# A change to a kernel

A Trainium2 kernel in raw Bass. Each change is traced through the code before it is run; then its result is given, and at the end why.

## The inputs

From the reference program:

~~~python
D_MODEL = 1024
BATCH = 1
SEQ = 1024
DEPTH = 2
GRID_W = 64
CTX_LEN = 256
RET_HEADS = 8
RET_DK = 64
RET_DV = 64
QK_WIDTH = RET_HEADS * RET_DK
RET_WIDTH = RET_HEADS * RET_DV
CONV_CH = 512
CONV_WIDTH = 31
MIX_WIDTH = RET_WIDTH + CONV_CH
D_FF = 4 * D_MODEL
CHUNK = 128
ROPE_BASE = 10000.0
LN_EPS = 1e-5
DEEPNORM_ALPHA = (2 * DEPTH) ** 0.25
DEEPNORM_BETA = (8 * DEPTH) ** -0.25
Q_OFF = 0
K_OFF = Q_OFF + QK_WIDTH
V_OFF = K_OFF + QK_WIDTH
G_OFF = V_OFF + RET_WIDTH
A_OFF = G_OFF + RET_WIDTH
B_OFF = A_OFF + CONV_CH
IN_WIDTH = B_OFF + CONV_CH
kernel_name = 'hybrid_retention_conformer_dit'
_drawn_inputs = setup_inputs
def setup_inputs(seed: int = 0) -> dict:
    key = jax.random.key(seed)
    ks = jax.random.split(key, 22)
    f32 = jnp.float32
    def nrm(k, shape, s):
        return jax.random.normal(k, shape, f32) * s
    base_rate = jnp.log(-jnp.log1p(-(2.0 ** (-5.0 - jnp.arange(RET_HEADS, dtype=f32)))))
    v_scale = jnp.ones((IN_WIDTH,), f32).at[V_OFF:G_OFF].set(DEEPNORM_BETA)
    return {
        'x': nrm(ks[0], (BATCH, SEQ, D_MODEL), 1.0),
        'c': nrm(ks[1], (BATCH, D_MODEL), 1.0),
        'ctx': nrm(ks[2], (BATCH, CTX_LEN, D_MODEL), 1.0),
        'c_ctx': nrm(ks[3], (D_MODEL,), 1.0),
        'w_ada': nrm(ks[4], (DEPTH, D_MODEL, 6 * D_MODEL), 0.5 * D_MODEL ** -0.5),
        'b_ada': nrm(ks[5], (DEPTH, 6 * D_MODEL), 0.01),
        'w_in': nrm(ks[6], (DEPTH, D_MODEL, IN_WIDTH), D_MODEL ** -0.5) * v_scale,
        'ret_log_rate_fwd': base_rate + nrm(ks[7], (DEPTH, RET_HEADS), 0.1),
        'ret_log_rate_bwd': base_rate + nrm(ks[8], (DEPTH, RET_HEADS), 0.1),
        'ret_gn_w': 1.0 + nrm(ks[9], (DEPTH, RET_WIDTH), 0.02),
        'ret_gn_b': nrm(ks[10], (DEPTH, RET_WIDTH), 0.02),
        'conv_w': nrm(ks[11], (DEPTH, CONV_WIDTH, CONV_CH), CONV_WIDTH ** -0.5),
        'conv_b': nrm(ks[12], (DEPTH, CONV_CH), 0.02),
        'conv_ln_w': 1.0 + nrm(ks[13], (DEPTH, CONV_CH), 0.02),
        'conv_ln_b': nrm(ks[14], (DEPTH, CONV_CH), 0.02),
        'w_out': nrm(ks[15], (DEPTH, MIX_WIDTH, D_MODEL), DEEPNORM_BETA * MIX_WIDTH ** -0.5),
        'ln1_w': 1.0 + nrm(ks[16], (DEPTH, D_MODEL), 0.02),
        'ln1_b': nrm(ks[17], (DEPTH, D_MODEL), 0.02),
        'w_ff1': nrm(ks[18], (DEPTH, D_MODEL, D_FF), D_MODEL ** -0.5),
        'w_ff2': nrm(ks[19], (DEPTH, D_FF, D_MODEL), DEEPNORM_BETA * D_FF ** -0.5),
        'ln2_w': 1.0 + nrm(ks[20], (DEPTH, D_MODEL), 0.02),
        'ln2_b': nrm(ks[21], (DEPTH, D_MODEL), 0.02),
    }
def setup_inputs(seed=0):
    import zlib
    import numpy as np
    out = dict(_drawn_inputs(seed))
    spreads = {}
    factors = {'b_ada': 6.312,
     'ret_log_rate_fwd': 22.648,
     'ret_log_rate_bwd': 22.712,
     'ret_gn_w': 41.925,
     'ret_gn_b': 41.938,
     'conv_b': 8.0,
     'conv_ln_w': 34.129,
     'conv_ln_b': 34.402}
    for name, (base, spread) in spreads.items():
        noise = np.random.default_rng([zlib.crc32(name.encode()), seed]).standard_normal(out[name].shape)
        drawn = base * np.exp(spread * noise) if base else spread * noise
        out[name] = jnp.asarray(drawn.astype(out[name].dtype))
    for name, factor in factors.items():
        out[name] = (out[name] * factor).astype(out[name].dtype)
    return out
~~~

## The kernel

This version passes the check below. Parts that the changes do not touch are left out, as marked.

~~~python
from contextlib import ExitStack
import numpy as np
import concourse.bass as bass
from concourse import mybir
from concourse.alu_op_type import AluOpType as ALU
F32 = mybir.dt.float32
F32R = mybir.dt.float32r
ACT = mybir.ActivationFunctionType
AX = mybir.AxisListType
P = 128
D = 1024
KT = D // P
DEPTH = 2
CTX_TILES, LAT_TILES = 2, 8
NT = CTX_TILES + LAT_TILES
NTOK = NT * P
HEADS, DK = 8, 64
PAIRS = HEADS // 2
CONV = 512
TAPS = 31
REACH = TAPS // 2
# ... lines 22 to 28 left out
BLK = 256
# ... lines 30 to 40 left out
UNIT_OF = {group: sum(2 if kind == "AB" else 4 for kind, _ in GROUPS[:i]) for i, group in enumerate(GROUPS)}
PROJ_BANKS = 3
# ... lines 43 to 46 left out
def conv_chain(layer):
    lat = len(chunks_of(layer)) - 2
    return [(tap, r) for r in (*range(lat, lat + 2), *range(lat)) for tap in range(TAPS)]
def mix_in_plan(layer):
    tiles = tiles_of(layer)
    runs = len(chunks_of(layer))
    steps = []
    for kind, i in GROUPS:
        if kind == "AB":
            steps += [(half, i, r) for r in range(runs) for half in "BA"]
        else:
            steps += [(kind, i, t) for t in range(NT)]
    def last_step(u):
        group = max((g for g in GROUPS if UNIT_OF[g] <= u), key=UNIT_OF.get)
        kind = group[0] if group[0] == "Q" else "BA"[u - UNIT_OF[group]]
        return max(n for n, st in enumerate(steps) if st[:2] == (kind, group[1]))
    loads = [(u, 0 if u < RING else last_step(u - RING)) for u in range(4, IN_UNITS + 4)]
# ... lines 64 to 74 stand in the diff
                if loads and loads[0][1] <= n:
                    plan.append(("load", loads.pop(0)[0]))
        if consumed and pieces:
            plan.append(("ada_load", *pieces[0]))
            consumed = False
# ... lines 80 to 120 stand in the diff
            ct, a = taps.pop(0)
            b = a
            while b < len(chain) and room > 0:
                room -= P * chunks_of(layer)[chain[b][1]][1] // 2
                b += 1
            plan.append(("taps", ct, a, b))
# ... lines 127 to 148 left out
    dist = i[None, :] - i[:, None]
    cols = np.stack([-(i + 1), -(P - i), -(P - 1 - i), -i], axis=1)
# ... lines 151 to 161 left out
def layer_counts(l):
    n = len(tiles_of(l))
    runs = len(chunks_of(l))
# ... lines 165 to 167 left out
    each = {
        1: "kdec_done mask_arg mask_exp zero_set",
        2: "dec_op one_added",
        n: "scaled cvt_done cnorm cn_var cn_pow conv_aff gn_cent gn_var gn_pow gn_norm mix_a mix_b mixtr_done "
           "cn_shift mix_hi mix_lo silu_g sq_done ln_var ln_pow ln_shift ln_act ln1_done ln2_var ln2_pow ln2_shift "
           "ln2_act ln2_done",
        n // 2: "ln_x ln_own ln2_x ln2_own",
# ... lines 175 to 189 stand in the diff
    for name in "y_done y_gated y_read".split():
# ... lines 191 to 196 stand in the diff
    es = ExitStack()
    with es:
# ... lines 199 to 206 left out
        cv_d = nc.dram_tensor("conv_columns", (DEPTH, 4, P, NTOK), F32, kind="Internal").ap()
        x_d = nc.dram_tensor("residual_rows", (LAT_TILES * P, D), F32, kind="Internal").ap()
# ... lines 209 to 218 left out
        KEEP, Y_SIZE = 656, 6400
        WORK = KEEP + NT * D + Y_SIZE
        work = sb("work", [P, WORK])
        def carver(at, limit):
            state = [at]
            def take(*shape):
# ... lines 225 to 228 left out
                if len(shape) == 2:
                    piece = piece.rearrange("p (a b) -> p a b", b=shape[1])
                elif len(shape) == 3:
                    piece = piece.rearrange("p (a b c) -> p a b c", b=shape[1], c=shape[2])
                return piece
            return take
        keep = carver(0, KEEP)
        ident = keep(P)
        expo = keep(4)
        neg_half = keep(16)
        decay = keep(2, HEADS)
# ... lines 240 to 246 stand in the diff
        bn = keep(2, 12)
        mv = keep(2, 2)
        rs = keep(2, 1)
        shift = keep(2, 1)
        cond = keep(KT, 2)
        cond_s = keep(KT, 2)
        gstat = keep(2, 3 * HEADS)
        XA = KEEP
# ... lines 255 to 281 stand in the diff
        gate_row = y(2, 512)
        g_in = y(2, 512)
# ... lines 284 to 293 left out
        H_AT = X_WORDS + 2 * W_WORDS
        ada_half = [plain[:, at + SLOTS:at + H_WORDS] for at in (H_AT, H_AT + H_WORDS)]
# ... lines 296 to 303 stand in the diff
        const_in, half_set = sem("const_in"), sem("half_set")
        cond_in, cond_ready = sem("cond_in"), sem("cond_ready")
# ... lines 306 to 311 left out
        counts, pairs = layer_counts(0)
        S = {name: sem(name) for name in counts}
# ... lines 314 to 321 left out
        BEFORE = [counted_before(l) for l in range(DEPTH)]
        PLANS = [mix_in_plan(l) for l in range(DEPTH)]
# ... lines 324 to 416 left out
        def project(pe, l, u0, t, out_ps, first_tile, last_tile, done, part=slice(0, 512)):
# ... lines 418 to 474 left out
        def ln_source_ready(eng, l, which, t_last):
# ... lines 476 to 479 left out
            else:
                eng.wait_ge(x_in[[CTX_TILES - 1, CTX_TILES + 3, NT - 1].index(t_last)], 16)
        def conv_ranges(l):
            lat = 2 * REACH + CTX_TILES * P
            runs = [(CTX_TILES * P, 512, lat), (CTX_TILES * P + 512, 512, lat + 512)]
            return ([(0, CTX_TILES * P, 0)] if l < DEPTH - 1 else []) + runs
        def has_query(l, t):
            return t in tiles_of(l)
        def queries_before(l, q):
            return sum(has_query(l, i % NT) for i in range(q))
# ... lines 490 to 495 stand in the diff
            sp.dma_start(ident, const_cols[:, 0:P]).then_inc(const_in, 16)
# ... lines 497 to 532 left out
            for l in range(DEPTH):
# ... lines 534 to 550 left out
                steps, plan = PLANS[l]
                q = 0
                R = len(conv_ranges(l))
                for a in plan:
                    if a[0] == "evac" and steps[a[1]][0] == "Q":
                        _, p, t = steps[a[1]]
                        if has_query(l, t):
                            sp.wait_ge(S["evac_q"], s0["evac_q"] + queries_before(l, q) + 1)
# ... lines 559 to 574 stand in the diff
                        ada_stored(a[1])
                        ada_bias_load(a[1])
                if l == 0:
                    ada_stored(ADA_OWN[-1] + 1)
# ... lines 579 to 585 stand in the diff
                    if j >= 2:
                        sp.wait_ge(S["z_read"], s0["z_read"] + j - 1)
                    if l:
                        src = x_d[(t - CTX_TILES) * P:(t - CTX_TILES + 1) * P, :]
                    elif t < CTX_TILES:
                        src = ctx[0, t * P:(t + 1) * P, :]
                    else:
                        src = x[0, (t - CTX_TILES) * P:(t - CTX_TILES + 1) * P, :]
                    sp.dma_start(X[:, t, :], src).then_inc(S["res_in"][j % 2], 16)
# ... lines 595 to 651 left out
        def _(pe):
# ... lines 653 to 673 left out
            for l in range(DEPTH):
# ... lines 675 to 709 left out
                for a in plan:
                    if a[0] == "proj":
# ... lines 712 to 715 left out
                        if steps[j][0] == "Q" and has_query(l, steps[j][2]):
                            pe.wait_ge(S["evac_q"], s0["evac_q"] + queries_before(l, qn[j + 1]))
                        elif steps[j][0] == "Q":
                            pe.wait_ge(S["v_ready"], s0["v_ready"] + qn[j + 1])
                        elif steps[j][0] == "B":
                            pe.wait_ge(S["sig_done"], s0["sig_done"] + bs[j + 1])
                        else:
                            pe.wait_ge(S["glu_done"], s0["glu_done"] + as_[j + 1])
# ... lines 724 to 755 stand in the diff
                        if k == 0:
# ... lines 757 to 759 left out
                ps_c, ps_z, ps_m = banks[4:6], banks[2:4], banks[0:2]
                for st in range(n + 3):
                    if st < n:
# ... lines 763 to 765 left out
                        elif st == 0:
                            pe.wait_ge(S["evac_q"], s0["evac_q"] + n * PAIRS)
# ... lines 768 to 774 stand in the diff
                        mm.then_inc(S["cvt_done"], 1)
# ... lines 776 to 868 left out
        def _(act):
# ... lines 870 to 891 left out
            for l in range(DEPTH):
# ... lines 893 to 913 left out
                for a in plan:
                    if a[0] == "load":
                        load(l, a[1])
                    elif a[0] == "ada_load":
                        _, s, k = a
                        act.wait_ge(ada_used, KT * s + k)
                        ada_piece_load(s, k)
                    elif a[0] == "masks":
                        act.wait_ge(S["small_in"], s0["small_in"] + (96 if l else 32))
                        nc.scalar.activation(decay, decay, ACT.Exp).then_inc(S["dec_op"], 1)
                        act.wait_ge(S["dec_op"], s0["dec_op"] + 1)
                        act.wait_ge(const_in, 32)
                        nc.scalar.activation(q_dec[:, :, 0], decay[:, 0, :], ACT.Exp, scale=expo[:, 0:1])
# ... lines 927 to 935 stand in the diff
                    elif a[0] == "evac":
                        i = a[1]
                        kind, p, t = steps[i]
                        ps = ps_proj[i % PROJ_BANKS]
                        if kind == "A":
                            continue
                        act.wait_ge(S["proj_done"], s0["proj_done"] + i + 1)
                        if kind == "B":
# ... lines 944 to 946 left out
                            nc.scalar.activation(sig[:, 0:w], ps[:, 0:w], ACT.Sigmoid).then_inc(S["sig_done"], 1)
                        else:
# ... lines 949 to 961 stand in the diff
                                    act.wait_ge(S["g_st"][q % 2], s0["g_st"] + 16 * (stored // 2))
                                nc.scalar.activation(g_out[:, q % 2, :], ps[:, 3 * P:4 * P], ACT.Copy).then_inc(S["evac_q"], 1)
                    elif a[0] == "post":
                        i = a[1]
# ... lines 966 to 998 stand in the diff
                        act.wait_ge(S["g_in"][st % 2], s0["g_in"] + 16 * (st // 2 + 1))
# ... lines 1000 to 1005 left out
                        nc.scalar.activation(X[:, T[st], 512:D], banks[4 + st % 2][:, :], ACT.Identity,
                                             bias=shift[:, st % 2, :], scale=rs[:, st % 2, :]).then_inc(S["cnorm"], 1)
# ... lines 1008 to 1080 left out
        def _(pool):
# ... lines 1082 to 1085 left out
            for l in range(DEPTH):
                s0, T = BEFORE[l], tiles_of(l)
                n = len(T)
                for u in range(2 if l else 0, 4):
                    split_low(pool, l, u)
# ... lines 1091 to 1097 stand in the diff
                    if a[0] == "load":
                        split_low(pool, l, a[1])
                    elif a[0] == "evac" and steps[a[1]][0] == "Q":
                        _, p, t = steps[a[1]]
                        if q == 0:
                            pool.wait_ge(S["rope_in"], s0["rope_in"] + 32)
                            pool.wait_ge(S["kdec_done"], s0["kdec_done"] + 1)
                        pool.wait_ge(S["qk_ready"], s0["qk_ready"] + q + 1)
                        if q >= 2:
                            pool.wait_ge(S["u_done"], s0["u_done"] + q - 1)
                        src = qk_raw[:, q % 2, :].rearrange("p (h f e) -> p h f e", h=4, e=2)
                        dst = qk_rot[:, q % 2, :].rearrange("p (h f e) -> p h f e", h=4, e=2)
                        tmp = rot_tmp.rearrange("p (h f e) -> p h f e", h=4, e=2)
                        if not has_query(l, t):
                            src, dst, tmp = (piece[:, 2:] for piece in (src, dst, tmp))
                        half = [P, 4 if has_query(l, t) else 2, DK // 2]
                        cos = rope[:, t, 0, :].unsqueeze(1).to_broadcast(half)
                        sin = rope[:, t, 1, :].unsqueeze(1).to_broadcast(half)
                        if q:
                            pool.wait_ge(S["rot_done"], s0["rot_done"] + 2 * q)
                        for e in range(2):
                            nc.gpsimd.tensor_tensor(dst[:, :, :, e], src[:, :, :, e], cos, ALU.mult).then_inc(S["rot_part"], 1)
                            nc.gpsimd.tensor_tensor(tmp[:, :, :, e], src[:, :, :, 1 - e], sin, ALU.mult).then_inc(S["rot_part"], 1)
# ... lines 1121 to 1134 stand in the diff
                        pool.wait_ge(S["cn_var"], s0["cn_var"] + st + 1)
                        nc.gpsimd.tensor_tensor(rs[:, st % 2, :], mv[:, st % 2, 1:2], neg_half[:, 0:1], ALU.pow).then_inc(S["cn_pow"], 1)
                        pool.wait_ge(S["gn_var"], s0["gn_var"] + st + 1)
                        nc.gpsimd.tensor_tensor(gstat[:, st % 2, 2 * HEADS:], gstat[:, st % 2, HEADS:2 * HEADS], neg_half[:, 0:HEADS], ALU.pow).then_inc(S["gn_pow"], 1)
                        o = X[:, T[st], 0:512]
                        if st == 0:
                            pool.wait_ge(S["rows_in"], s0["rows_in"] + 96)
# ... lines 1142 to 1186 left out
        def _(dve):
# ... lines 1188 to 1225 left out
            for l in range(DEPTH):
                s0, T = BEFORE[l], tiles_of(l)
                n = len(T)
                for s in range(0 if l else ADA_FIRST):
# ... lines 1230 to 1232 left out
                    last = nc.vector.tensor_scalar(columns, turned, float(s), None, ALU.add)
# ... lines 1234 to 1240 left out
                mid = REACH + CTX_TILES * P
                nc.vector.memset(u_t[:, :, mid:mid + 2 * REACH], 0.0)
                link(nc.vector.memset(u_t[:, :, UT - REACH:UT], 0.0))
                steps, plan = PLANS[l]
# ... lines 1245 to 1252 stand in the diff
                        _, ct, r = steps[i]
                        t0, nt = chunks_of(l)[r]
                        dve.wait_ge(S["proj_done"], s0["proj_done"] + i + 1)
                        dve.wait_ge(S["sig_done"], s0["sig_done"] + as_[i] + 1)
                        if ct >= 2:
                            dve.wait_ge(S["conv_op"], s0["conv_op"] + (ct - 1) * TAPS * R)
                        at = REACH + t0 * P + (2 * REACH if t0 >= CTX_TILES else 0)
                        nc.vector.tensor_tensor(u_t[:, ct % 2, at:at + nt * P], ps_proj[i % PROJ_BANKS][:, 0:nt * P], sig[:, 0:nt * P], ALU.mult).then_inc(S["glu_done"], 1)
                    elif a[0] == "ada_row":
                        ada_bias(a[1])
                    elif a[0] == "masks":
# ... lines 1264 to 1267 left out
                        for h in range(HEADS):
                            link(nc.vector.tensor_scalar(masks[:, h, :], dist[:, 1, :], decay[:, 1, h:h + 1], None, ALU.mult))
                            last = nc.vector.scalar_tensor_tensor(masks[:, h, :], dist[:, 0, :], decay[:, 0, h:h + 1], masks[:, h, :], ALU.mult, ALU.add)
                            if h < HEADS - 1:
                                link(last)
                        last.then_inc(S["mask_arg"], 1)
                        dve.wait_ge(S["mask_exp"], s0["mask_exp"] + 1)
                        link(nc.vector.scalar_tensor_tensor(masks, masks, K_SCALE, ident_s.unsqueeze(1).to_broadcast([P, HEADS, P]), ALU.mult, ALU.add))
                    elif a[0] == "scan":
                        p = a[1]
                        base = 2 * NT * p
# ... lines 1279 to 1315 stand in the diff
                        if (ct, a0) == (0, 0):
                            dve.wait_ge(S["conv_in"], s0["conv_in"] + 80)
                        if a0 == 0:
# ... lines 1319 to 1326 stand in the diff
                            acc_ps = ps_conv[:, 0:w]
                            if tap == 0:
                                if ct or i:
                                    dve.wait_ge(S["conv_op"], before)
# ... lines 1331 to 1337 stand in the diff
                        t, par = T[st], st % 2
                        ps = banks[4 + par]
                        o = X[:, t, 0:512].rearrange("p (h e) -> p h e", h=HEADS)
                        xc = X[:, t, 512:D]
                        mean, var, rstd = (gstat[:, par, i * HEADS:(i + 1) * HEADS] for i in range(3))
# ... lines 1343 to 1480 left out
~~~

## The check

Each version is built for the chip and then run in the instruction-level simulator with its race detector on. The run must end, and the outputs must be finite and agree with the reference within bounds. A version can fail by a data race, a semaphore race, a deadlock, NaN or inf, wrong values, a read of memory that it has not written, or a refusal by the build. The simulator fills memory that was never written with NaN and refuses most reads of bytes that still belong to an earlier tile.

## Change 1, to the kernel above

~~~diff
--- before.py
+++ after.py
@@ -64,11 +64,11 @@
     chain = conv_chain(layer)
     group_end = {last_step(UNIT_OF[g] + (1 if g[0] == "AB" else 3)) for g in GROUPS}
     plan, evacs, posts, ready = [], list(range(len(steps))), [i for i, st in enumerate(steps) if st[0] == "Q"], []
-    scored, valued, scanned, evac_at, taps = set(), set(), set(), {}, []
+    valued, evac_at, taps, to_score, to_attend = set(), {}, [], [], []
     n = 0
     pieces = [(s, k) for s in (() if layer else ADA_OWN) for k in range(KT)]
     finished, stored, pause, consumed = [], [], 2, False
-    while n < len(steps) or posts or len(valued) < PAIRS * len(tiles) or pieces or finished or stored:
+    while n < len(steps) or posts or to_score or to_attend or len(valued) < PAIRS * len(tiles) or pieces or finished or stored:
         if n < len(steps):
             plan.append(("proj", n))
             for k in range(2 if n in group_end else 1):
@@ -80,41 +80,37 @@
         if finished:
             plan.append(("ada_row", finished[0]))
             stored.append((finished.pop(0), n))
-        now = ready[:1] if ready and ready[0] in scored else []
-        if n < len(steps):
-            for p, t in now:
-                plan.append(("values", p, t))
-                valued.add(ready.pop(0))
-            if ready:
-                plan.append(("scores", *ready[0]))
-                scored.add(ready[0])
-        else:
-            following = [x for x in ready if x not in scored][:1]
-            for x in following:
-                plan.append(("scores", *x))
-                scored.add(x)
-            for p, t in now:
-                plan.append(("values", p, t))
-                valued.add(ready.pop(0))
+        scores_now, to_score = to_score, []
+        attend_now, to_attend = to_attend, []
+        tail = n > len(steps) + 1
+        for p, t in ready[:1]:
+            plan.append(("values", p, t, tail, attend_now[0] if attend_now and not tail else None))
+            valued.add(ready.pop(0))
+        for p, t in attend_now:
+            plan.append(("attend", p, t))
         while evacs and evacs[0] <= n:
             kind, p, t = steps[evacs[0]]
-            if kind == "Q" and p and t in tiles and (p - 1, t) not in valued:
-                break
             if kind == "A":
                 assert all(ct > p - 2 for ct, _ in taps)
                 if t == runs - 1:
                     taps.append((p, 0))
             plan.append(("evac", evacs[0]))
             evac_at[evacs.pop(0)] = n
-        k = 0
-        while posts and k < 2 and evac_at.get(posts[0], n) < n:
+        while posts and evac_at.get(posts[0], n) < n:
             kind, p, t = steps[posts[0]]
-            plan.append(("post", posts.pop(0)))
-            k += 1
+            if p and t in tiles and (p - 1, t) not in valued:
+                break
+            plan.append(("post", posts.pop(0), scores_now[0] if scores_now else None))
+            if t in tiles:
+                to_score.append((p, t))
             if t == NT - 1:
                 plan.append(("scan", p))
                 assert not p or all((p - 1, u) in valued for u in tiles)
                 ready += [(p, u) for u in tiles]
+            break
+        for p, t in scores_now:
+            plan.append(("scores", p, t))
+            to_attend.append((p, t))
         width = 4 * P if n >= len(steps) or steps[n][0] == "Q" else chunks_of(layer)[steps[n][2]][1] * P
         room = 3 * width
         while taps and room > 0:
@@ -175,15 +171,15 @@
     }
     counts = {name: k for k, names in each.items() for name in names.split()}
     counts.update(
-        small_in=96 if l else 32, mod2_in=64, conv_in=80, rope_in=32, rows_in=96, gate_in=64, gate2_in=32, ln2_in=32, cv_st=64,
+        small_in=96 if l else 32, mod2_in=64, conv_in=80, rope_in=32, rows_in=96, gate_in=64, gate2_in=32, ln2_in=32,
         tr_in=t_in + t_mlp, hi_in=t_in + t_mlp, mod_in=t_in + t_mlp, split_in=t_in + t_mlp, gn_aff=2 * n,
         proj_done=2 * conv_steps + q_tiles, post_evac=ret_steps,
         sig_done=conv_steps, glu_done=conv_steps, conv_op=4 * TAPS * runs, scan_op=2 * NT * PAIRS,
         rot_part=4 * q_tiles, rot_done=2 * q_tiles,
         z_done=2 * n, z_read=2 * n)
-    for name in "qk_ready v_ready vdec_done u_done u_evac".split():
+    for name in "qk_ready v_ready ksc_done u_done u_evac".split():
         counts[name] = q_tiles
-    for name in "evac_q qd_done sd_done score_done prob_done val_done comb_a comb_b comb_done".split():
+    for name in "evac_q qsc_done sd_done score_done prob_done att_done att_evac val_done comb_done".split():
         counts[name] = ret_steps
     for name in "h_done relu_done h_sq h_high h_split".split():
         counts[name] = hidden
@@ -191,6 +187,7 @@
         counts[name] = shares
     pairs = {"g_st": 8 * ret_steps, "o_st": 8 * ret_steps}
     pairs.update({name: 8 * n for name in "o_in g_in cv_in res_in".split()})
+    pairs["cv_st"] = 32 * runs
     return counts, pairs
 def build(nc, x, c, ctx, c_ctx, w_ada, b_ada, w_in, rate_f, rate_b, gn_w, gn_b, conv_w, conv_b,
           cln_w, cln_b, w_out, ln1_w, ln1_b, w_ff1, w_ff2, ln2_w, ln2_b, const_cols, const_rope, out):
@@ -240,7 +237,7 @@
         q_dec = keep(HEADS, 2)
         k_dec = keep(HEADS, 2)
         k_dec_raw = keep(HEADS, 2)
-        c_dec = keep(2, PAIRS)
+        c_dec = keep(HEADS)
         cw = keep(4, TAPS)
         cb = keep(4)
         modc = keep(4, 2, KT)
@@ -255,27 +252,27 @@
         YA = XA + NT * D
         X = work[:, XA:YA].rearrange("p (t d) -> p t d", d=D)
         m = carver(XA, WORK)
-        v_sb = m(NT, P)
-        qk_t = m(NT, 2, P)
-        kv_u = m(NT, 2, DK)
-        state = m(NT, 2, DK)
+        qd_t = m(NT, 2 * P)
+        o_intra = m(NT, P)
+        kv_u = m(NT, P)
+        state = m(NT, P)
         u_t = m(2, UT)
-        acc = m(NTOK)
+        acc = m(2, 4 * P)
         rope = m(NT, 2, DK // 2)
         masks = m(HEADS, P)
+        v_sb = m(4, P)
+        k_t = m(2, P)
         qk_raw = m(2, 2 * P)
         qk_rot = m(2, 2 * P)
         rot_tmp = m(2 * P)
-        v_dec = m(2 * P)
+        k_sc = m(2 * P)
         g_out = m(2, P)
         probs = m(2, 2 * P)
-        diag_both = m(8 * P)
-        q_diag = diag_both[:, 0:4 * P].rearrange("p (a b) -> p a b", a=2)
-        s_diag = diag_both[:, 4 * P:].rearrange("p (a b) -> p a b", a=2)
-        inter = m(2 * P)
+        q_diag = m(2, 2 * P)
+        s_both = m(2, P)
         o_out = m(2, P)
         sig = m(512)
-        dist = inter.rearrange("p (a b) -> p a b", b=P)
+        dist = o_intra[:, 0:2, :]
         ident_s = o_out[:, 0, :]
         y = carver(YA, WORK)
         rows = y(4, 512)
@@ -296,8 +293,9 @@
         ada_b = [work[:, WORK - 2 * P:WORK], plain[:, ADA_PIECES_FIRST * D:ADA_PIECES_FIRST * D + 2 * P]]
         banks = [es.enter_context(nc.psum_tensor(f"bank{i}", [P, 512], F32)) for i in range(8)]
         ps_proj = banks[0:PROJ_BANKS]
-        ps_tr, ps_u = banks[4][:, 0:2 * P], banks[4][:, 2 * P:]
-        ps_sc, ps_o = banks[5][:, 0:2 * P], banks[6]
+        ps_tr = banks[4]
+        ps_sc, ps_u = banks[5][:, 0:2 * P], banks[5][:, 2 * P:3 * P]
+        ps_att = banks[6][:, P:2 * P]
         ps_conv, ps_ada = banks[3], banks[7]
         raw_in = [sem(f"raw_in{i}") for i in range(2)]
         w_high, w_ready, w_used = sem("w_high"), sem("w_ready"), sem("w_used")
@@ -490,6 +488,11 @@
         def row_of(l, p, t):
             T = tiles_of(l)
             return p * len(T) + T.index(t)
+        F_ORDER = list(range(NT))
+        B_ORDER = [1, 0] + list(range(NT - 1, CTX_TILES - 1, -1))
+        HALVES = [(slice(0, DK), F_ORDER), (slice(DK, P), B_ORDER)]
+        def ps_value(l, r, tail):
+            return (banks[r % 3] if tail else banks[6])[:, 0:P]
         block = es.enter_context(nc.Block())
         @block.sync
         def _(sp):
@@ -559,16 +562,18 @@
                             sp.dma_start(g_d[l, t * P:(t + 1) * P, p * P:(p + 1) * P], g_out[:, q % 2, :]).then_inc(S["g_st"][q % 2], 16)
                         q += 1
                     if a[0] == "values":
-                        _, p, t = a
+                        _, p, t, _, _ = a
                         r = row_of(l, p, t)
                         sp.wait_ge(S["comb_done"], s0["comb_done"] + r + 1)
                         sp.dma_start(o_d[l, t * P:(t + 1) * P, p * P:(p + 1) * P], o_out[:, r % 2, :]).then_inc(S["o_st"][r % 2], 16)
                     if a[0] == "taps":
                         _, ct, a0, a1 = a
-                        if a1 == TAPS * R:
-                            sp.wait_ge(S["conv_op"], s0["conv_op"] + (ct + 1) * TAPS * R)
-                            c0 = conv_ranges(l)[0][0]
-                            sp.dma_start(cv_d[l, ct, :, c0:], acc[:, c0:]).then_inc(S["cv_st"], 16)
+                        for k in range(R):
+                            if a0 < TAPS * (k + 1) <= a1:
+                                g = ct * R + k
+                                at, w, _ = conv_ranges(l)[conv_chain(l)[TAPS * k][1]]
+                                sp.wait_ge(S["conv_op"], s0["conv_op"] + (g + 1) * TAPS)
+                                sp.dma_start(cv_d[l, ct, :, at:at + w], acc[:, g % 2, 0:w]).then_inc(S["cv_st"][g % 2], 16)
                     if a[0] == "ada_row":
                         ada_store(a[1])
                     if a[0] == "ada_bias" and a[1] in ADA_OWN:
@@ -579,7 +584,7 @@
                 for par in range(2):
                     sp.wait_ge(S["g_st"][par], s0["g_st"] + 16 * (n * PAIRS // 2))
                     sp.wait_ge(S["o_st"][par], s0["o_st"] + 16 * (n * PAIRS // 2))
-                sp.wait_ge(S["cv_st"], s0["cv_st"] + 64)
+                    sp.wait_ge(S["cv_st"][par], s0["cv_st"] + 32 * R)
                 def residual(j):
                     t = T[j]
                     sp.wait_ge(S["mixtr_done"], s0["mixtr_done"] + j + 1)
@@ -724,32 +729,61 @@
                         project_step(i)
                     elif a[0] == "post":
                         q = qn[a[1]]
+                        _, p, t = steps[a[1]]
                         pe.wait_ge(S["rot_done"], s0["rot_done"] + 2 * (q + 1))
-                        pe.wait_ge(S["vdec_done"], s0["vdec_done"] + q + 1)
+                        pe.wait_ge(S["ksc_done"], s0["ksc_done"] + q + 1)
+                        pe.wait_ge(S["v_ready"], s0["v_ready"] + q + 1)
                         if q:
                             pe.wait_ge(S["u_evac"], s0["u_evac"] + q)
                         src = qk_rot[:, q % 2, :]
-                        if has_query(l, steps[a[1]][2]):
-                            for h in range(2):
-                                nc.tensor.transpose(ps_tr[:, h * P:(h + 1) * P], src[:, h * P:(h + 1) * P], ident)
-                        nc.tensor.matmul(ps_u[:, 0:2 * P], src[:, P:2 * P], v_dec, start=True, stop=True).then_inc(S["u_done"], 1)
+                        if has_query(l, t):
+                            pe.wait_ge(S["qsc_done"], s0["qsc_done"] + row_of(l, p, t) + 1)
+                            for i, piece in enumerate((src, qk_raw[:, q % 2, :])):
+                                for h in range(2):
+                                    nc.tensor.transpose(ps_tr[:, (2 * i + h) * P:(2 * i + h + 1) * P], piece[:, h * P:(h + 1) * P], ident)
+                        scored = sum(1 for b in plan[:plan.index(a)] if b[0] == "scores")
+                        if scored:
+                            pe.wait_ge(S["prob_done"], s0["prob_done"] + scored)
+                        for h in range(2):
+                            mm = nc.tensor.matmul(ps_u[:, h * DK:(h + 1) * DK], k_sc[:, h * P:(h + 1) * P], v_sb[:, q % 4, h * DK:(h + 1) * DK], start=True, stop=True)
+                        mm.then_inc(S["u_done"], 1)
                     elif a[0] == "scores":
                         _, p, t = a
                         r = row_of(l, p, t)
-                        pe.wait_ge(S["qd_done"], s0["qd_done"] + r + 1)
+                        pe.wait_ge(S["post_evac"], s0["post_evac"] + r + 1)
                         if r:
                             pe.wait_ge(S["prob_done"], s0["prob_done"] + r)
-                        nc.tensor.matmul(ps_sc[:, 0:2 * P], qk_t[:, t, 1, :], q_diag[:, r % 2, :], start=True, stop=True).then_inc(S["score_done"], 1)
+                        posted = sum(1 for b in plan[:plan.index(a)] if b[0] == "post" and b[2] != (p, t))
+                        pe.wait_ge(S["u_evac"], s0["u_evac"] + posted)
+                        nc.tensor.matmul(ps_sc[:, 0:2 * P], k_t[:, r % 2, :], q_diag[:, r % 2, :], start=True, stop=True).then_inc(S["score_done"], 1)
+                    elif a[0] == "attend":
+                        _, p, t = a
+                        r, q = row_of(l, p, t), p * NT + t
+                        pe.wait_ge(S["prob_done"], s0["prob_done"] + r + 1)
+                        if r:
+                            pe.wait_ge(S["att_evac"], s0["att_evac"] + r)
+                        earlier = [b for b in plan[:plan.index(a)] if b[0] == "values" and b[4] != (p, t) and not b[3]]
+                        if earlier:
+                            pe.wait_ge(S["comb_done"], s0["comb_done"] + len(earlier))
+                        for h in range(2):
+                            mm = nc.tensor.matmul(ps_att[:, h * DK:(h + 1) * DK], probs[:, r % 2, h * P:(h + 1) * P], v_sb[:, q % 4, h * DK:(h + 1) * DK], start=True, stop=True)
+                        mm.then_inc(S["att_done"], 1)
                     elif a[0] == "values":
-                        _, p, t = a
+                        _, p, t, tail, _ = a
                         r = row_of(l, p, t)
-                        pe.wait_ge(S["prob_done"], s0["prob_done"] + r + 1)
                         pe.wait_ge(S["sd_done"], s0["sd_done"] + r + 1)
-                        if r:
-                            pe.wait_ge(S["comb_b"], s0["comb_b"] + r)
+                        if tail:
+                            pe.wait_ge(S["evac_q"], s0["evac_q"] + n * PAIRS)
+                            pe.wait_ge(S["comb_done"], s0["comb_done"] + r - 2)
+                        else:
+                            if r:
+                                pe.wait_ge(S["comb_done"], s0["comb_done"] + r)
+                            attended = sum(1 for b in plan[:plan.index(a)] if b[0] == "attend")
+                            if attended:
+                                pe.wait_ge(S["att_evac"], s0["att_evac"] + attended)
                         for h in range(2):
-                            nc.tensor.matmul(ps_o[:, h * DK:(h + 1) * DK], probs[:, r % 2, h * P:(h + 1) * P], v_sb[:, t, h * DK:(h + 1) * DK], start=True, stop=True)
-                        nc.tensor.matmul(ps_o[:, P:3 * P], qk_t[:, t, 0, :], s_diag[:, r % 2, :], start=True, stop=True).then_inc(S["val_done"], 1)
+                            mm = nc.tensor.matmul(ps_value(l, r, tail)[:, h * DK:(h + 1) * DK], qd_t[:, t, h * P:(h + 1) * P], s_both[:, r % 2, h * DK:(h + 1) * DK], start=True, stop=True)
+                        mm.then_inc(S["val_done"], 1)
                     elif a[0] == "ada":
                         _, s, k = a
                         pe.wait_ge(piece_in, 32 * (KT * (s - ADA_FIRST) + k + 1))
@@ -768,7 +802,8 @@
                             pe.wait_ge(S["post_evac"], s0["post_evac"] + n * PAIRS)
                             pe.wait_ge(S["u_evac"], s0["u_evac"] + NT * PAIRS)
                             pe.wait_ge(S["prob_done"], s0["prob_done"] + n * PAIRS)
-                            pe.wait_ge(S["comb_b"], s0["comb_b"] + n * PAIRS)
+                            pe.wait_ge(S["comb_done"], s0["comb_done"] + n * PAIRS)
+                            pe.wait_ge(S["att_evac"], s0["att_evac"] + n * PAIRS)
                             pe.wait_ge(S["conv_op"], s0["conv_op"] + 4 * TAPS * len(chunks))
                         for ct in range(4):
                             mm = nc.tensor.transpose(ps_c[st % 2][:, ct * P:(ct + 1) * P], cv_in[:, st % 2, ct, :], ident)
@@ -927,9 +962,8 @@
                         nc.scalar.activation(q_dec[:, :, 1], decay[:, 1, :], ACT.Exp, scale=expo[:, 1:2])
                         nc.scalar.activation(k_dec_raw[:, :, 0], decay[:, 0, :], ACT.Exp, scale=expo[:, 2:3])
                         nc.scalar.activation(k_dec_raw[:, :, 1], decay[:, 1, :], ACT.Exp, scale=expo[:, 3:4])
-                        for h in range(2):
-                            rows64 = slice(h * DK, (h + 1) * DK)
-                            last = nc.scalar.activation(c_dec[rows64, :, :], decay[rows64, :, h::2], ACT.Exp, scale=-float(P))
+                        for d, (half, _) in enumerate(HALVES):
+                            last = nc.scalar.activation(c_dec[half, :], decay[half, d, :], ACT.Exp, scale=-float(P))
                         last.then_inc(S["dec_op"], 1)
                         act.wait_ge(S["mask_arg"], s0["mask_arg"] + 1)
                         nc.scalar.activation(masks, masks, ACT.Exp).then_inc(S["mask_exp"], 1)
@@ -949,13 +983,13 @@
                             q = qn[i]
                             if q >= 2:
                                 act.wait_ge(S["rot_done"], s0["rot_done"] + 2 * (q - 1))
+                                act.wait_ge(S["u_done"], s0["u_done"] + q - 1)
                             own = slice(0 if has_query(l, t) else P, 2 * P)
                             nc.scalar.activation(qk_raw[:, q % 2, own], ps[:, own], ACT.Copy).then_inc(S["qk_ready"], 1)
-                            if p:
-                                act.wait_ge(S["vdec_done"], s0["vdec_done"] + q - NT + 1)
-                                if t in T:
-                                    act.wait_ge(S["val_done"], s0["val_done"] + row_of(l, p - 1, t) + 1)
-                            nc.scalar.activation(v_sb[:, t, :], ps[:, 2 * P:3 * P], ACT.Copy).then_inc(S["v_ready"], 1)
+                            if q >= 4:
+                                act.wait_ge(S["u_done"], s0["u_done"] + q - 3)
+                                act.wait_ge(S["att_done"], s0["att_done"] + queries_before(l, q - 3))
+                            nc.scalar.activation(v_sb[:, q % 4, :], ps[:, 2 * P:3 * P], ACT.Copy).then_inc(S["v_ready"], 1)
                             if has_query(l, t):
                                 stored = queries_before(l, q)
                                 if stored >= 2:
@@ -966,33 +1000,39 @@
                         kind, p, t = steps[i]
                         q = qn[i]
                         act.wait_ge(S["u_done"], s0["u_done"] + q + 1)
+                        if a[2]:
+                            act.wait_ge(S["score_done"], s0["score_done"] + row_of(l, *a[2]) + 1)
                         if has_query(l, t):
-                            nc.scalar.activation(qk_t[:, t, :, :], ps_tr.rearrange("p (a b) -> p a b", b=P), ACT.Copy).then_inc(S["post_evac"], 1)
+                            r = row_of(l, p, t)
+                            if r >= 2:
+                                act.wait_ge(S["score_done"], s0["score_done"] + r - 1)
+                            if p:
+                                act.wait_ge(S["val_done"], s0["val_done"] + row_of(l, p - 1, t) + 1)
+                            nc.scalar.activation(k_t[:, r % 2, :], ps_tr[:, P:2 * P], ACT.Copy)
+                            for h in range(2):
+                                r64 = slice(h * DK, (h + 1) * DK)
+                                nc.scalar.activation(q_diag[r64, r % 2, h * P:(h + 1) * P], ps_tr[r64, 0:P], ACT.Copy)
+                            nc.scalar.activation(qd_t[:, t, :], ps_tr[:, 2 * P:], ACT.Copy).then_inc(S["post_evac"], 1)
                         if p:
                             act.wait_ge(S["scan_op"], s0["scan_op"] + 2 * NT * p)
-                        for h in range(2):
-                            r64 = slice(h * DK, (h + 1) * DK)
-                            last = nc.scalar.activation(kv_u[r64, t, :, :], ps_u[r64, h * P:(h + 1) * P].rearrange("p (a b) -> p a b", b=DK), ACT.Copy)
+                        for half, order in HALVES:
+                            last = nc.scalar.activation(kv_u[half, order.index(t), :], ps_u[half, :], ACT.Copy)
                         last.then_inc(S["u_evac"], 1)
-                    elif a[0] == "scores":
+                    elif a[0] == "attend":
                         _, p, t = a
                         r = row_of(l, p, t)
-                        if r >= 2:
-                            act.wait_ge(S["score_done"], s0["score_done"] + r - 1)
-                        act.wait_ge(S["post_evac"], s0["post_evac"] + r + 1)
-                        for h in range(2):
-                            r64 = slice(h * DK, (h + 1) * DK)
-                            last = nc.scalar.activation(q_diag[r64, r % 2, h * P:(h + 1) * P], qk_t[r64, t, 0, :], ACT.Copy)
-                        last.then_inc(S["qd_done"], 1)
+                        act.wait_ge(S["att_done"], s0["att_done"] + r + 1)
+                        if p:
+                            act.wait_ge(S["comb_done"], s0["comb_done"] + row_of(l, p - 1, t) + 1)
+                        nc.scalar.activation(o_intra[:, t, :], ps_att, ACT.Copy).then_inc(S["att_evac"], 1)
                     elif a[0] == "values":
-                        _, p, t = a
+                        _, p, t, _, _ = a
                         r = row_of(l, p, t)
                         act.wait_ge(S["scan_op"], s0["scan_op"] + 2 * NT * (p + 1))
                         if r >= 2:
                             act.wait_ge(S["val_done"], s0["val_done"] + r - 1)
-                        for h in range(2):
-                            r64 = slice(h * DK, (h + 1) * DK)
-                            last = nc.scalar.activation(s_diag[r64, r % 2, h * P:(h + 1) * P].rearrange("p (a b) -> p a b", b=DK), state[r64, t, :, :], ACT.Copy)
+                        for half, order in HALVES:
+                            last = nc.scalar.activation(s_both[half, r % 2, :], state[half, order.index(t), :], ACT.Copy)
                         last.then_inc(S["sd_done"], 1)
                 for st in range(n + 2):
                     if st < n:
@@ -1091,7 +1131,7 @@
                 pool.wait_ge(S["split_in"], s0["split_in"] + N_IN0)
                 if l:
                     pool.wait_ge(x_st, 32)
-                nc.gpsimd.memset(diag_both, 0.0).then_inc(S["zero_set"], 1)
+                nc.gpsimd.memset(q_diag, 0.0).then_inc(S["zero_set"], 1)
                 steps, plan = PLANS[l]
                 q = 0
                 for a in plan:
@@ -1121,14 +1161,18 @@
                         pool.wait_ge(S["rot_part"], s0["rot_part"] + 4 * (q + 1))
                         nc.gpsimd.tensor_tensor(dst[:, :, :, 0], dst[:, :, :, 0], tmp[:, :, :, 0], ALU.subtract).then_inc(S["rot_done"], 1)
                         nc.gpsimd.tensor_tensor(dst[:, :, :, 1], dst[:, :, :, 1], tmp[:, :, :, 1], ALU.add).then_inc(S["rot_done"], 1)
-                        pool.wait_ge(S["v_ready"], s0["v_ready"] + q + 1)
+                        pool.wait_ge(S["rot_done"], s0["rot_done"] + 2 * (q + 1))
                         if q:
                             pool.wait_ge(S["u_done"], s0["u_done"] + q)
                         kd = k_dec_raw if (l == DEPTH - 1 and t < CTX_TILES) else k_dec
                         by_head = [P, 2, 2, DK]
-                        nc.gpsimd.tensor_tensor(v_dec.rearrange("p (h d e) -> p h d e", h=2, d=2),
-                                                v_sb[:, t, :].rearrange("p (h e) -> p h e", h=2).unsqueeze(2).to_broadcast(by_head),
-                                                kd[:, 2 * p:2 * p + 2, :].unsqueeze(3).to_broadcast(by_head), ALU.mult).then_inc(S["vdec_done"], 1)
+                        scaled = [(k_sc, P, kd, "ksc_done")]
+                        if has_query(l, t):
+                            scaled.append((qk_raw[:, q % 2, :], 0, q_dec, "qsc_done"))
+                        for to, at, dec, done in scaled:
+                            nc.gpsimd.tensor_tensor(to.rearrange("p (h d e) -> p h d e", h=2, d=2),
+                                                    qk_rot[:, q % 2, at:at + P].rearrange("p (h e) -> p h e", h=2).unsqueeze(2).to_broadcast(by_head),
+                                                    dec[:, 2 * p:2 * p + 2, :].unsqueeze(3).to_broadcast(by_head), ALU.mult).then_inc(S[done], 1)
                         q += 1
                 for st in range(n + 1):
                     if st < n:
@@ -1245,8 +1289,6 @@
                 qn, bs, as_ = ([sum(st[0] == kind for st in steps[:i]) for i in range(len(steps) + 1)] for kind in "QBA")
                 runs = conv_ranges(l)
                 R = len(runs)
-                F_ORDER = list(range(NT))
-                B_ORDER = [1, 0] + list(range(NT - 1, CTX_TILES - 1, -1))
                 for a in plan:
                     if a[0] == "evac" and steps[a[1]][0] == "A":
                         i = a[1]
@@ -1279,37 +1321,31 @@
                         dve.wait_ge(S["u_evac"], s0["u_evac"] + NT * (p + 1))
                         if p:
                             dve.wait_ge(S["sd_done"], s0["sd_done"] + n * p)
-                        nc.vector.memset(state[:, F_ORDER[0], 0, :], 0.0).then_inc(S["scan_op"], 1)
-                        nc.vector.memset(state[:, B_ORDER[0], 1, :], 0.0).then_inc(S["scan_op"], 1)
+                        for h in range(2):
+                            nc.vector.memset(state[:, 0, h * DK:(h + 1) * DK], 0.0).then_inc(S["scan_op"], 1)
                         for k in range(1, NT):
-                            for d, order in enumerate((F_ORDER, B_ORDER)):
-                                dve.wait_ge(S["scan_op"], s0["scan_op"] + base + 2 * k + d - 1)
-                                nc.vector.scalar_tensor_tensor(state[:, order[k], d, :], state[:, order[k - 1], d, :], c_dec[:, d, p:p + 1],
-                                                               kv_u[:, order[k - 1], d, :], ALU.mult, ALU.add).then_inc(S["scan_op"], 1)
+                            for h in range(2):
+                                dve.wait_ge(S["scan_op"], s0["scan_op"] + base + 2 * k + h - 1)
+                                cols = slice(h * DK, (h + 1) * DK)
+                                nc.vector.scalar_tensor_tensor(state[:, k, cols], state[:, k - 1, cols], c_dec[:, 2 * p + h:2 * p + h + 1],
+                                                               kv_u[:, k - 1, cols], ALU.mult, ALU.add).then_inc(S["scan_op"], 1)
                     elif a[0] == "scores":
                         _, p, t = a
                         r = row_of(l, p, t)
                         dve.wait_ge(S["score_done"], s0["score_done"] + r + 1)
                         if r >= 2:
-                            dve.wait_ge(S["val_done"], s0["val_done"] + r - 1)
+                            dve.wait_ge(S["att_done"], s0["att_done"] + r - 1)
                         nc.vector.tensor_tensor(probs[:, r % 2, :], ps_sc[:, 0:2 * P], masks[:, 2 * p:2 * p + 2, :].rearrange("p a b -> p (a b)"), ALU.mult).then_inc(S["prob_done"], 1)
                     elif a[0] == "values":
-                        _, p, t = a
+                        _, p, t, tail, beside = a
                         r = row_of(l, p, t)
                         dve.wait_ge(S["val_done"], s0["val_done"] + r + 1)
-                        if r:
-                            dve.wait_ge(S["comb_done"], s0["comb_done"] + r)
-                        by_dir = inter.rearrange("p (h d e) -> p h d e", h=2, d=2)
-                        nc.vector.tensor_tensor(inter.rearrange("p (a e) -> p a e", e=DK), ps_o[:, P:3 * P].rearrange("p (a e) -> p a e", e=DK),
-                                                q_dec[:, 2 * p:2 * p + 2, :].rearrange("p a b -> p (a b)").unsqueeze(2).to_broadcast([P, 4, DK]), ALU.mult).then_inc(S["comb_a"], 1)
-                        dve.wait_ge(S["comb_a"], s0["comb_a"] + r + 1)
-                        nc.vector.tensor_tensor(by_dir[:, :, 0, :], ps_o[:, 0:P].rearrange("p (h e) -> p h e", h=2),
-                                                by_dir[:, :, 0, :], ALU.add).then_inc(S["comb_b"], 1)
-                        dve.wait_ge(S["comb_b"], s0["comb_b"] + r + 1)
+                        if beside:
+                            dve.wait_ge(S["att_done"], s0["att_done"] + row_of(l, *beside) + 1)
+                        dve.wait_ge(S["att_evac"], s0["att_evac"] + r + 1)
                         if r >= 2:
                             dve.wait_ge(S["o_st"][r % 2], s0["o_st"] + 16 * (r // 2))
-                        nc.vector.tensor_tensor(o_out[:, r % 2, :].rearrange("p (h e) -> p h e", h=2), by_dir[:, :, 0, :],
-                                                by_dir[:, :, 1, :], ALU.add).then_inc(S["comb_done"], 1)
+                        nc.vector.tensor_tensor(o_out[:, r % 2, :], ps_value(l, r, tail), o_intra[:, t, :], ALU.add).then_inc(S["comb_done"], 1)
                     elif a[0] == "taps":
                         _, ct, a0, a1 = a
                         chain = conv_chain(l)
@@ -1319,8 +1355,9 @@
                             dve.wait_ge(S["glu_done"], s0["glu_done"] + (ct + 1) * R)
                         for i in range(a0, a1):
                             (tap, r), before = chain[i], s0["conv_op"] + ct * TAPS * R + i
-                            if i == TAPS - 1 and ct:
-                                dve.wait_ge(S["cv_st"], s0["cv_st"] + 16 * ct)
+                            g = ct * R + i // TAPS
+                            if tap == TAPS - 1 and g >= 2:
+                                dve.wait_ge(S["cv_st"][g % 2], s0["cv_st"] + 16 * (g // 2))
                             at, w, src = runs[r]
                             taps_in = u_t[:, ct % 2, src + tap:src + tap + w]
                             wcol = cw[:, ct, tap:tap + 1]
@@ -1331,7 +1368,7 @@
                                 nc.vector.tensor_scalar(acc_ps, taps_in, wcol, cb[:, ct:ct + 1], ALU.mult, ALU.add).then_inc(S["conv_op"], 1)
                             else:
                                 dve.wait_ge(S["conv_op"], before)
-                                into = acc[:, at:at + w] if tap == TAPS - 1 else acc_ps
+                                into = acc[:, g % 2, 0:w] if tap == TAPS - 1 else acc_ps
                                 nc.vector.scalar_tensor_tensor(into, taps_in, wcol, acc_ps, ALU.mult, ALU.add).then_inc(S["conv_op"], 1)
                 for st in range(n + 3):
                     if st < n:
~~~

### Trace

1. Hunks in order.
- Planner: at most one post per trip, scores one trip after a post, attend one trip after scores. Values carry `tail` and a neighbour; posts carry `scores_now[0]`.
- Counters: `ksc_done`, `qsc_done`, `att_done`, `att_evac` replace `vdec_done`, `qd_done`, `comb_a`, `comb_b`; `cv_st` becomes a pair.
- `c_dec` becomes [HEADS]; the `m` carve is rearranged; `dist` moves into `o_intra`.
- PSUM: `ps_tr` is bank 4, `ps_sc` and `ps_u` bank 5, `ps_att` bank 6 columns 128-255, values bank 6 columns 0-127 or banks 0-2.
- SP stores conv runs from a two-slot `acc`.
- PE, ACT, Pool and DVE bodies follow the new dataflow.

2. Space. From 656: qd_t 2560 → 3216, o_intra → 4496, kv_u → 5776, state → 7056. With UT = 1340 (15+256+30+1024+15), u_t → 9736, acc → 10760, rope → 11400, masks → 12424, v_sb → 12936, k_t → 13192, qk_raw → 13704, qk_rot → 14216, rot_tmp → 14472, k_sc → 14728, g_out → 14984, probs → 15496, q_diag → 16008, s_both → 16264, o_out → 16520, sig → 17032. WORK is 17296 and `ada_b[0]` begins at 17040. The old carve also ended at 17032. It fits. `c_dec` keeps 8 words.

3. Do rope and dist now lie over X? YA is 10896, so rope's first 136 words and all of dist are in the X range, where earlier both were above YA. Their DMA waits are in left-out lines, so this cannot be settled. The printed Pool wait on `split_in` and `x_st` before its memset treats the whole overlay as one region. Inside the layer, `o_intra` is first written after `att_done`, which follows `prob_done`, which DVE issues after the masks that read dist.

4. Algebra. `k_sc` is [token, (h d e)]. The matmul of `k_sc[:, h*P:(h+1)*P]` with head h of v gives rows (d e), columns h*64+v. `HALVES` gives rows 0-63 the forward order and 64-127 the backward order. `c_dec[half]` takes `decay[half, d, :]`. State k uses state k-1 and kv_u k-1, both indexed by order. `qd_t` head h has rows (d e), so its product with `s_both` sums both directions. `q_dec` is applied per token before the transpose. The values agree.

5. Is `q_dec` ready for Pool? ACT writes it before the `c_dec` operation that raises `dec_op`. Pool waits for `kdec_done` at q = 0, though the DVE lines that raise it are left out. Since ACT's evac at q = 2 needs rot_done of q = 0, the masks item must stand early in the plan, before the first post finishes.

6. qk_raw and k_sc. Pool reads `qk_rot` after `rot_done` 2(q+1), writes `k_sc` after `u_done` q, then overwrites qk_raw[q%2]. PE waits for `qsc_done` and transposes. ACT refills slot q%2 after `u_done` q-1, i.e. post q-2. For q = 2 that is 1, post 0. Tiles without a query skip the q part.

7. v_sb with 4 slots. Evac q = 4 waits for `u_done` 1 and `att_done` queries_before(1) = 1 in layer 0. Tile 0 is evacuated in trip i, posted i+1, scored i+2, attended i+3; evac 4 is in trip i+4. All precede it in the plan. In layer 1, q = 6 waits for queries_before(3) = 1, tile 2. Correct.

8. Can the post guard stall and deadlock evac? Post (p-1,9) is in trip k; values (p-1,0) in k+1 stand before post (p,0), which comes in k+1 at the earliest, and both then advance one per trip. In layer 1 tiles 0 and 1 are free of the guard and values lead. No lag builds.

9. Bank 5. PE post waits for `prob_done` of all earlier scores and `u_evac` q. PE scores waits for u_evac of all posts except the one beside it; for that one ACT waits for `score_done` before reading ps_u. So PE writes are kept from both readers. ACT's forward wait closes no cycle: PE scores needs only earlier post_evac, u_evac and prob_done.

10. After `score_done`, may DVE read ps_sc while ACT reads ps_u in the same bank? Nothing orders them. The Trainium skill's PSUM page says two reads by different engines in one bank and quadrant collide on the chip. The bytes are disjoint and both are reads; whether the race detector counts that is not shown.

11. Bank 6. Attend waits for `att_evac` r and for comb_done of earlier non-tail values except its neighbour; DVE waits for that neighbour's `att_done`. Values waits for comb_done r and att_evac of all earlier attends. PE against readers is closed, with no cycle: attend needs prob_done of a prior trip. DVE and ACT may again read together, as in step 10.

12. Tail. Value r uses bank r%3 and waits for comb_done r-2, which covers r-3, and for all Q evacuations. The A/B side depends on GROUPS, left out; earlier projection waits cover all but the last three steps.

13. k_t, q_diag: post row r waits for `score_done` r-1, score r-2. qd_t waits for val_done of (p-1,t). o_intra waits for comb_done of (p-1,t). probs waits for att_done r-1. s_both waits for val_done r-1. q_diag's zeros come from the Pool memset; the wait on `zero_set` is in left-out lines, but no printed ACT line held one before either. `s_both` is fully written, so needs no zeros.

14. Scan counts: k = 1, h = 0 waits base+1; k = 9, h = 1 waits base+18, exactly state 8's second half. kv_u reuse waits for `scan_op` 2·NT·p.

15. Conv. Layer 0, R = 3: g = 2 waits cv_st[0] ≥ 16, g = 11 waits cv_st[1] ≥ 80. Each parity ends at 96 = 32·3; layer 1 ends at 64. SP waits for conv_op (g+1)·31 and takes the range of the run that DVE just ended. Store g cannot be issued before store g-2 landed, so one semaphore never has two in flight.

16. Overlay after the mixer: SP waits for all o_st, g_st and cv_st; the last comb follows every value, attend and scan. PE waits for comb_done and att_evac before reusing banks.

17. Forecast. No certain fault was found. The riskiest new access is ACT's read of ps_u beside PE's scores write in bank 5, closed by `act.wait_ge(S["score_done"], ...)` in the post. What remains is simultaneous ACT and DVE reading of banks 5 and 6, and the unseen loads of dist and rope; either would show as a race. A pass is the likelier result.

Verdict before the run: it passes the check (chance of passing: 68 in 100).

### Result

The version failed with a data race.

~~~text
PsumBankConflict: PSUM bank conflict (core 0): Activation READ(bank5) and the earlier DVE READ(bank5) both use PSUM bank 5, partitions 0-31, and nothing orders them: the earlier instruction is DVE instruction #135 and engine Activation is only synchronized with DVE instructions through #117.
Prior Instruction I-15491 : DVE TensorTensor wait:S[score_done]>=1 out=[dt.float32@work_set+14984:[[17296, 128], [1, 256]]] in=[dt.float32@bank5_set:[[512, 128], [1, 256]], dt.float32@work_set+11400:[[17296, 128], [1, 256]]] op=AluOpType.mult  update:S[prob_done]++1
Current Instruction I-10329 : ACT Activation out=[dt.float32@work_set+4624:[[17296, 64], [1, 128]]] in=[dt.float32@bank5_set+256:[[512, 64], [1, 128]], 0, 1, 0] func=ActivationFunctionType.Copy 
~~~

## Trying a fix

Step 10: DVE's `ps_sc` read into `probs` (#135) and ACT's `bank5_set+256` copy into `kv_u` slot 1 (+4624) follow one `score_done`. DVE must await the neighbouring post's `u_evac`: an ACT wait on `prob_done` would deadlock against `scan`. Step 11's bank 6 pair needs ACT to await `comb_done`.

~~~diff
--- before.py
+++ after.py
@@ -1023,4 +1023,7 @@
                         r = row_of(l, p, t)
                         act.wait_ge(S["att_done"], s0["att_done"] + r + 1)
+                        combined = sum(1 for b in plan[:plan.index(a)] if b[0] == "values" and not b[3])
+                        if combined:
+                            act.wait_ge(S["comb_done"], s0["comb_done"] + combined)
                         if p:
                             act.wait_ge(S["comb_done"], s0["comb_done"] + row_of(l, p - 1, t) + 1)
@@ -1334,4 +1337,6 @@
                         r = row_of(l, p, t)
                         dve.wait_ge(S["score_done"], s0["score_done"] + r + 1)
+                        posted = sum(1 for b in plan[:plan.index(a)] if b[0] == "post")
+                        dve.wait_ge(S["u_evac"], s0["u_evac"] + posted)
                         if r >= 2:
                             dve.wait_ge(S["att_done"], s0["att_done"] + r - 1)
~~~

In bank 5 ACT now reads first and DVE follows; in bank 6 DVE reads first and ACT follows. Existing PE waits separate later rounds. Both new waits name items earlier in the plan, so no cycle appears: `scan` stays ahead of DVE's scores, and the neighbouring attend's matmul does not need its own evacuation. No space or counter total changes. The left-out loads of `rope` and `dist` remain the main risk of a hidden race. Chance of passing: 76 in 100.

The patched version passed the check.

The run confirms bank 5's order: ACT copies `ps_u`, then DVE reads `ps_sc`. The patched version was not run on a chip. The bank 6 wait was not tried alone, so its need rests on the code. The patch cures the fault rather than quieting the check. It gives up overlap: `probs` waits for the neighbouring post's `kv_u` copies, and the `o_intra` copy waits for the neighbouring values' sum.

## Why change 1 failed

The rule comes from the Trainium skill's PSUM page and from the message: two engines may not access one bank and quadrant at once, reads included, disjoint columns included. Before the change each of these banks had one reading engine in the plan's retention items (post, scores, values): ACT read bank 4, and DVE read banks 5 and 6.

On a chip the page measured an error status on every run of such overlapping streams, and mostly wrong data in the colliding reads, so overlapping reads would do harm.

The trace in hindsight. Step 10 found the exact pair, then left it open: "whether the race detector counts that is not shown". The same step cited the collision rule for reads, so the finding was complete before the run. Step 17 then discounted it as "No certain fault was found".

Step 11 named a second fault of the same kind in bank 6. DVE waits for the neighbour's `att_done` but only for its own row's `att_evac`, so the pair is unordered in the failing version. No run reported it, since the first run stopped at bank 5 and the patched version orders both pairs.

The trace did not compare readers per bank with the starting kernel, which would have shown that sharing between ACT and DVE was new in the retention items. The space sums of step 2 hold and match the message's offsets.

To carry over. When a change alters which engines use a PSUM bank, list every engine that reads or writes it and require an order between accesses by different engines to the same 32-partition quadrant of that bank, two readers with disjoint columns included. Accesses to different quadrants of one bank need no such order. A shared wait on the producing matmul releases both readers and does not order them.
